# A change to a kernel

A Trainium2 kernel in raw Bass. Each change is traced through the code before it is run; then its result is given, and at the end why.

## The inputs

From the reference program:

~~~python
D_MODEL = 1024
BATCH = 1
SEQ = 2048
DEPTH = 1
DEC_BATCH = 1
DEC_SEQ = 64
PAST_LEN = 256
CHUNK = 64
N_META = 16
HEAD_DIM = 64
SWA_HEADS = 8
SWA_KV_HEADS = 2
SWA_GROUP = SWA_HEADS // SWA_KV_HEADS
WINDOW = 128
WINDOW_CHUNKS = WINDOW // CHUNK
DIFF_HEADS = 4
DIFF_V_DIM = 2 * HEAD_DIM
SWA_Q_W = SWA_HEADS * HEAD_DIM
SWA_KV_W = SWA_KV_HEADS * HEAD_DIM
DIFF_QK_W = DIFF_HEADS * 2 * HEAD_DIM
DIFF_V_W = DIFF_HEADS * DIFF_V_DIM
PROJ_W = SWA_Q_W + 2 * SWA_KV_W + 2 * DIFF_QK_W + DIFF_V_W
MIX_W = SWA_Q_W + DIFF_V_W
D_FF = -(-8 * D_MODEL // (3 * 256)) * 256
ROPE_THETA = 10000.0
NORM_EPS = 1e-6
Q_BLOCK = 128
ATTN_SCALE = HEAD_DIM ** -0.5
kernel_name = 'hymba_swa_sink_diff_attn_stream_step'
_drawn_inputs = setup_inputs
def setup_inputs(seed: int = 0) -> dict:
    key = jax.random.key(seed)
    ks = jax.random.split(key, 24)
    nrm = jax.random.normal
    f32 = jnp.float32
    swa_rows = min(WINDOW, PAST_LEN)
    return {
        'x_prompt': nrm(ks[0], (BATCH, SEQ, D_MODEL), f32),
        'x_sample': nrm(ks[1], (DEC_BATCH, DEC_SEQ, D_MODEL), f32),
        'cache_swa_k': nrm(ks[2], (DEPTH, DEC_BATCH, N_META + swa_rows, SWA_KV_HEADS, HEAD_DIM), f32),
        'cache_swa_v': nrm(ks[3], (DEPTH, DEC_BATCH, N_META + swa_rows, SWA_KV_HEADS, HEAD_DIM), f32),
        'cache_diff_k': nrm(ks[4], (DEPTH, DEC_BATCH, N_META + PAST_LEN, DIFF_HEADS, 2, HEAD_DIM), f32),
        'cache_diff_v': nrm(ks[5], (DEPTH, DEC_BATCH, N_META + PAST_LEN, DIFF_HEADS, DIFF_V_DIM), f32),
        'meta_tokens': nrm(ks[6], (N_META, D_MODEL), f32),
        'norm_mix_g': 1.0 + 0.02 * nrm(ks[7], (DEPTH, D_MODEL), f32),
        'w_in': nrm(ks[8], (DEPTH, D_MODEL, PROJ_W), f32) * D_MODEL ** -0.5,
        'attn_sinks': 0.5 * nrm(ks[9], (DEPTH, SWA_HEADS), f32),
        'lambda_q1': 0.1 * nrm(ks[10], (DEPTH, HEAD_DIM), f32),
        'lambda_k1': 0.1 * nrm(ks[11], (DEPTH, HEAD_DIM), f32),
        'lambda_q2': 0.1 * nrm(ks[12], (DEPTH, HEAD_DIM), f32),
        'lambda_k2': 0.1 * nrm(ks[13], (DEPTH, HEAD_DIM), f32),
        'subln_g': 1.0 + 0.02 * nrm(ks[14], (DEPTH, DIFF_V_DIM), f32),
        'w_out': nrm(ks[15], (DEPTH, MIX_W, D_MODEL), f32) * MIX_W ** -0.5,
        'norm_ffn_g': 1.0 + 0.02 * nrm(ks[16], (DEPTH, D_MODEL), f32),
        'w_gate': nrm(ks[17], (DEPTH, D_MODEL, D_FF), f32) * D_MODEL ** -0.5,
        'w_up': nrm(ks[18], (DEPTH, D_MODEL, D_FF), f32) * D_MODEL ** -0.5,
        'w_down': nrm(ks[19], (DEPTH, D_FF, D_MODEL), f32) * D_FF ** -0.5,
        'final_norm_g': 1.0 + 0.02 * nrm(ks[20], (D_MODEL,), f32),
    }
def setup_inputs(seed=0):
    import zlib
    import numpy as np
    out = dict(_drawn_inputs(seed))
    spreads = {}
    factors = {'attn_sinks': 26.12,
     'lambda_q1': 8.0,
     'subln_g': 5.259,
     'norm_ffn_g': 4.312,
     'final_norm_g': 8.667}
    for name, (base, spread) in spreads.items():
        noise = np.random.default_rng([zlib.crc32(name.encode()), seed]).standard_normal(out[name].shape)
        drawn = base * np.exp(spread * noise) if base else spread * noise
        out[name] = __import__('jax').numpy.asarray(drawn.astype(out[name].dtype))
    for name, factor in factors.items():
        out[name] = (out[name] * factor).astype(out[name].dtype)
    return out
~~~

## The kernel

This version passes the check below. Parts that the changes do not touch are left out, as marked.

~~~python
import math
from contextlib import ExitStack
import numpy as np
import concourse.bass as bass
from concourse import mybir
f32 = mybir.dt.float32
f16 = mybir.dt.float16
bf16 = mybir.dt.bfloat16
i32 = mybir.dt.int32
ACT = mybir.ActivationFunctionType
ALU = mybir.AluOpType
AX = mybir.AxisListType
RMAX = bass.bass_isa.ReduceOp.max
P = 128
# ... lines 15 to 17 left out
META = 16
DEC = 64
# ... lines 20 to 32 left out
NT = SEQ // P
# ... lines 34 to 159 left out
def phase_project(g, WH, WL, K1, VH, VL, MW):
    nc, dram = g.nc, g.dram
    with ExitStack() as ctx:
# ... lines 163 to 189 left out
        with nc.Block() as block:
            @block.sync
            def _(sp):
# ... lines 193 to 233 left out
                for n, (at, rows) in enumerate(((0, P), (P, P), (2 * P, META))):
                    sp.wait_ge(kv_hi, NTT + n)
                    sp.wait_ge(kv_lo, NTT + n)
                    for name, a, b in (("cache_diff_k", C_KD, C_VD), ("cache_diff_v", C_VD, PROJ)):
                        src = dram[name].rearrange("a b r h c d -> (a b r) (h c d)" if name[-1] == "k"
                                                   else "a b r h d -> (a b r) (h d)")
                        sp.dma_start(Z[0:rows, a:b], src[at:at + rows, :]).then_inc(cache_in, 16)
# ... lines 241 to 343 left out
            def _(act):
# ... lines 345 to 357 left out
                def values(i, k):
                    lo, hi = {1: (C_VA, C_QD), 4: (C_VD, 1920), 5: (1920, PROJ)}[k]
                    act.wait_ge(z_ok, 6 * i + k + 1)
                    if k < 5:
                        act.wait_ge(rot_mul, 5 * i + k + 1)
                    nc.scalar.activation(Z[:, lo:hi], ZP[k % 3][:, lo - 384 * k:hi - 384 * k], ACT.Copy,
                                         scale=col(S_ZI)).then_inc(v_ok, 1)
# ... lines 365 to 375 left out
                def step(i, b, first, last):
# ... lines 377 to 381 left out
                    values(i, 1)
# ... lines 383 to 386 left out
                    values(i, 4)
                    values(i, 5)
# ... lines 389 to 453 left out
    before = {0: {0: 1, 1: 1, 2: 2}, 1: {0: 2, 1: 3, 2: 3}}[b][w]
# ... lines 455 to 462 left out
def phase_window(g):
    nc, dram = g.nc, g.dram
    with ExitStack() as ctx:
# ... lines 466 to 499 left out
        s_ok, e_ok, pl_ok, av_ok, o_out, n_step = (
# ... lines 501 to 511 left out
        with nc.Block() as block:
# ... lines 513 to 552 left out
            def _(dve):
# ... lines 554 to 598 left out
                def normalise(i, b, j, first):
                    n0 = 6 * i + 3 * j
                    dve.wait_ge(av_ok, n0 + 3)
# ... lines 602 to 654 left out
            def _(act):
# ... lines 656 to 683 left out
                def exps(i, u, first):
                    S = SP[u % 3][:, :].rearrange("p (h n) -> p h n", h=GRP)
                    act.wait_ge(s_ok, 6 * i + u + 1)
                    if not first:
                        act.wait_ge(av_ok, 6 * i + u - 5)
                    parts = {0: ((slice(HD, HD + META), slice(0, P)),),
                             1: ((slice(HD, P), slice(0, HD)),),
                             2: ((slice(0, HD), slice(0, P)), (slice(HD, P), slice(HD, P)))}[u % 3]
                    for rows, q in parts:
                        nc.scalar.activation(PH[u][rows, :, q], S[rows, :, q], ACT.Exp, scale=SC[rows, S_SC:S_SC + 1])
                        last = nc.scalar.activation(PF[u][rows, :, q], S[rows, :, q], ACT.Exp, scale=SC[rows, S_SC:S_SC + 1])
                    last.then_inc(e_ok, 1)
# ... lines 696 to 699 left out
                exps(0, 0, True)
                exps(0, 1, True)
                def step(i, b, first, last):
                    if not last:
                        q_hi(i + 1, 1 - b)
                    exps(i, 2, first)
                    if not last:
                        q1T_out(i + 1, 1 - b)
                    exps(i, 3, first)
                    exps(i, 4, first)
                    exps(i, 5, first)
                    if not last:
                        q2T_out(i + 1, 1 - b)
                        sink_exps(i + 1, 1 - b)
                        exps(i + 1, 0, False)
                        exps(i + 1, 1, False)
                row_tiles(act, step)
            @block.tensor
            def _(pe):
# ... lines 719 to 730 left out
                        pe.wait_ge(q2_out, i)
                    for h in range(HS):
                        last = nc.tensor.transpose(TQ[:, h * P:(h + 1) * P], QH[:, h, :], g.ident[:, :])
                    last.then_inc(t1_ok, 1)
                def q2T(i):
                    pe.wait_ge(m_ok, i + 1)
                    pe.wait_ge(q1_out, i + 1)
                    for h in range(HS):
                        last = nc.tensor.transpose(TQ[0:HD + 2, h * P:(h + 1) * P], QL[:, h, :], g.ident[:, :])
                    last.then_inc(t2_ok, 1)
                def row_max(i, b, rounds=range(4)):
                    own, before, meta = key_tiles(i)
                    if 0 in rounds:
                        pe.wait_ge(q1_out, i + 1)
                    for r in rounds:
                        if not (isinstance(i, int) and i == 0 and r == 0):
                            pe.wait_ge(red_ok, 4 * i + r - 1)
                        for n in range(2):
                            h, o = 2 * r + n, 208 * n
                            k = SK[:, h // GRP, :]
                            for a, w, c in ((0, HD, before * P + HD), (HD, META, meta * P + HD), (HD + META, P, own * P)):
                                last = nc.tensor.matmul(MP[r % 2][:, o + a:o + a + w], Q1[b][:, h, :], k[:, bass.ds(c, w)],
                                                        start=True, stop=True)
                        last.then_inc(mx_ok, 1)
                def scores(i, b, u, first):
                    j = u // 3
                    if not first:
                        pe.wait_ge(e_ok, 6 * i + u - 2)
                    if u == 0:
                        pe.wait_ge(q2_out, i + 1)
                    t = unit_tile(i, u)
                    h = slice(GRP * j, GRP * j + GRP)
                    nc.tensor.matmul(SP[u % 3][:, :], SK[:, j, bass.ds(t * P, P)], Q1[b][:, h, :], start=True, stop=False)
                    nc.tensor.matmul(SP[u % 3][:, :], SK2[:, j, bass.ds(t * P, P)], Q2[b][:, h, :],
                                     start=False, stop=True).then_inc(s_ok, 1)
                def values(i, u, first):
                    j = u // 3
                    pe.wait_ge(pl_ok, 6 * i + u + 1)
                    if u % 3 == 0 and not first:
                        pe.wait_ge(o_out, 2 * i + j - 1)
                    t = unit_tile(i, u)
                    for h in range(GRP):
                        out = OP[j][:, h * SVW:(h + 1) * SVW]
                        lead = u % 3 == 0 and h == 0
                        nc.tensor.matmul(out, PH[u][:, h, :], vt(SVH, t, j), start=lead, stop=False, skip_group_check=True)
                        nc.tensor.matmul(out, PH[u][:, h, :], vt(SVL, t, j), start=False, stop=False, skip_group_check=True)
                        last = nc.tensor.matmul(out, PL[u][:, h, :], vt(SVH, t, j), start=False, stop=u % 3 == 2,
                                                skip_group_check=True)
                    last.then_inc(av_ok, 1)
                q1T(0)
                pe.wait_ge(k2_ok, 1)
                row_max(0, 0)
                q2T(0)
                scores(0, 0, 0, True)
                scores(0, 0, 1, True)
                def step(i, b, first, last):
                    for u in range(6):
                        if u < 4:
                            scores(i, b, u + 2, first and u + 2 < 3)
                        if not last:
                            if u == 5:
                                q2T(i + 1)
                                scores(i + 1, 1 - b, 0, False)
                            if u == 0:
                                q1T(i + 1)
                            if u == 2:
                                row_max(i + 1, 1 - b, (0, 1))
                            if u == 3:
                                row_max(i + 1, 1 - b, (2, 3))
                        values(i, u, first)
                    if not last:
                        scores(i + 1, 1 - b, 1, False)
                row_tiles(pe, step)
POOL_EVERY = 3
class Stage:
    def __init__(self, n, unit_base, piece_base, store_base, dve_base, pool_base):
        self.n, self.unit_base, self.piece_base, self.store_base = n, unit_base, piece_base, store_base
        self.dve_base, self.pool_base = dve_base, pool_base
        rows, every = slice(0, P), slice(0, 4 * P)
        if n < NT // 4:
# ... lines 811 to 817 stand in the diff
            for q in range(4):
                keys = (t0 + q + 1) * P
                k = -(-(keys + META) // 512)
                others = min(512 * (k - 1), keys - P)
                at = 0
                for m in range(k - 1):
                    w = min(512, others - at)
                    self.pieces.append((q, m, [(at, w)], w, w))
                    at += w
                self.pieces.append((q, k - 1, [(TS * P + DEC, META), (at, keys - at)], META + keys - at - CH,
                                    META + keys - at))
            self.slots = [1 + max(p[1] for p in self.pieces if p[0] == q) for q in range(4)]
        else:
            self.tile0, self.nq = TS, 1
            c = slice(0, P)
            self.units = [(NT + 1, "full0", 0, ((rows, c),)), (NT + 2, "full1", 0, ((rows, c),)),
                          (NT + 3, "cached", 0, ((slice(0, META), c),)), (TS, "new", 0, ((slice(0, DEC), c),))]
            self.pieces = [(0, 0, [((NT + 1) * P, PAST + META), (TS * P, DEC)], PAST + META + DEC, PAST + META + DEC)]
            self.slots = [1]
        self.U, self.NP = len(self.units), len(self.pieces)
        self.pool_lo = list(range(2, self.U - 4, POOL_EVERY))
        self.dve_lo = [u for u in range(self.U) if u not in self.pool_lo]
    def lo_count(self, h, c, u):
        by_pool = u in self.pool_lo
        mine, base = (self.pool_lo, self.pool_base) if by_pool else (self.dve_lo, self.dve_base)
        return by_pool, base + h * (2 * len(mine)) + (c * len(mine) + mine.index(u) + 1)
    def cols(self, u):
        return (self.nq - self.units[u][2]) * P
def phase_differential(g, K1, VH, VL):
    nc, dram = g.nc, g.dram
    stages, ub, pb, sb_, db, gb = [], 1, 1, 0, 1, 0
    for n in range(NT // 4 + 1):
        st = Stage(n, ub, pb, sb_, db, gb)
        stages.append(st)
        ub, pb, sb_ = ub + HC * st.U, pb + HC * st.NP, sb_ + HDIF
        db, gb = db + HC * len(st.dve_lo), gb + HC * len(st.pool_lo)
    with ExitStack() as ctx:
        K2 = g.sb("kT_hi_max", [HD + 2, HC, NKT * P], f16, ctx)
        QF = g.sb("dq_rows", [P, 4, HC * HD], f32, ctx)
        QH = [g.sb(f"dq_hi_hi{n}", [P, HC, P], f16, ctx) for n in range(2)]
        QL = g.sb("dq_lo_max", [P, 4, HC, HD + 2], f16, ctx)
# ... lines 859 to 865 stand in the diff
        MP_ = g.sb("drow_max_parts", [P, 4, HC, 5], f32, ctx)
        MX = g.sb("drow_max", [P, 4, HC], f32, ctx)
        RD = g.sb("dden", [P, 3, 4], f32, ctx)
        O1 = g.sb("dfirst", [P, 4, VD], f32, ctx)
        OD = [g.sb(f"ddiff{n}", [P, 4, VD], f32, ctx) for n in range(2)]
        SQ = g.sb("dsquares", [P, VD], bf16, ctx)
        RS = g.sb("dstats", [P, 4, 4], f32, ctx)
        CO = g.sb("dconsts", [P, 3, 4], f32, ctx)
        TQ = g.ps("dqT_ps", [P, HC * P], f16, ctx)
        MB = [g.ps("dmax_ps", [P, 512], f32, ctx), TQ[:, :].bitcast(f32)]
        SP = [g.ps(f"ds_ps{n}", [P, 512], f32, ctx) for n in range(2)]
        OP = [[g.ps(f"do_ps{c}{n}", [P, 512], f32, ctx) for n in range(2)] for c in range(2)]
        SC = g.SC
        col = lambda c: SC[:, c:c + 1]
        s = lambda n: g.sem("d_" + n)
        (q_in, zero_ok, k2_ok, qh_ok, ql_ok, t1_ok, t2_ok, q1_out, q2_out, mx_ok, red_ok, m_ok, m_step, s_ok,
         e_ok, pl_ok, av_ok, r_step, o_out, od_ok, sq_ok, rs_step, f_ok, const_ok) = (s(n) for n in (
             "q_in", "zero", "k2", "qh", "ql", "q1T", "q2T", "q1_out", "q2_out", "max_ps", "reduced", "max",
             "max_step", "scores", "exp", "p_lo", "av", "recip_step", "o_out", "diff", "squares", "stat_step", "normed",
             "consts"))
        stored = [s("stored0"), s("stored1")]
        pool_lo_ok = s("pool_p_lo")
        vt = lambda V, t, h: V[:, bass.ds((t * HDIF + h) * VW, VW)]
        kt = lambda K, h, c, t: K[:, :, :].rearrange("p h n -> p (h n)")[:, bass.ds((2 * h + c) * NKT * P + t * P, P)]
        q0 = [0, 4, 8, 12, 16, 17]
        def heads(eng, body):
            with eng.Fori(0, HDIF) as h:
                body(h)
        with nc.Block() as block:
            @block.sync
            def _(sp):
                def load(st):
                    if st.n > 0:
                        sp.wait_ge(ql_ok, q0[st.n])
                    r = st.tile0 * P
                    sp.dma_start(QF[:, 0:st.nq, :], g.scr[r:r + st.nq * P, C_QD:C_KD].rearrange("(q p) c -> p q c", p=P))\
                        .then_inc(q_in, 16)
                for x in range(2):
                    sp.sem_inc(stored[x], 16)
                load(stages[0])
                for st in stages:
                    if st.n + 1 < len(stages):
                        load(stages[st.n + 1])
                    with sp.Fori(0, HDIF // 2) as pair:
                        hh = pair * 2
                        for x in range(2):
                            c = sp.snap(HS * HD + (hh + x) * VD)
                            sp.wait_ge(f_ok, st.store_base + hh + x + 1)
                            r = st.tile0 * P
                            sp.dma_start(g.mix[r:r + st.nq * P, bass.ds(c, VD)].rearrange("(q p) c -> p q c", p=P),
                                         OD[x][:, 0:st.nq, :]).then_inc(stored[x], 16)
                for x in range(2):
                    sp.wait_ge(stored[x], 16 * (2 * len(stages) + 1))
            @block.gpsimd
            def _(pool):
                link = Chain(pool, zero_ok)
                link(nc.gpsimd.memset(K2[HD:HD + 2, :, :], MROW))
                for name in widths:
                    if name[:4] != "full":
                        for buf in (PF, PH, PL):
                            link(nc.gpsimd.memset(buf[name][:, :], 0.0))
                link(nc.gpsimd.memset(CO[:, 1, :], EPS))
                link(nc.gpsimd.memset(CO[:, 2, :], -0.5))
                pool.wait_ge(const_ok, 2)
                def pool_lo(st, h, c, u):
                    b = st.units[u][1]
                    w = st.cols(u)
                    pool.wait_ge(e_ok, st.unit_base + h * (2 * st.U) + (c * st.U + u + 1))
                    nc.gpsimd.tensor_tensor(PL[b][:, 0:w], PF[b][:, 0:w], PH[b][:, 0:w], ALU.subtract).then_inc(pool_lo_ok, 1)
                def finish(st, h, x):
                    n = st.store_base + h + x
                    nq = slice(0, st.nq)
                    pool.wait_ge(sq_ok, n + 1)
                    nc.gpsimd.tensor_tensor(RS[:, 1, nq], RS[:, 0, nq], CO[:, 0, nq], ALU.mult).then_inc(rs_step, 1)
                    pool.wait_ge(rs_step, 4 * n + 2)
                    nc.gpsimd.tensor_tensor(RS[:, 2, nq], RS[:, 1, nq], CO[:, 1, nq], ALU.add).then_inc(rs_step, 1)
                    pool.wait_ge(rs_step, 4 * n + 3)
                    nc.gpsimd.tensor_tensor(RS[:, 3, nq], RS[:, 2, nq], CO[:, 2, nq], ALU.pow).then_inc(rs_step, 1)
                    pool.wait_ge(rs_step, 4 * n + 4)
                    nc.gpsimd.tensor_tensor(RS[:, 2, nq], RS[:, 3, nq], g.AI4[:, nq], ALU.mult).then_inc(rs_step, 1)
# ... lines 946 to 949 left out
                for st in stages:
                    with pool.Fori(0, HDIF // 2) as pair:
                        hh = pair * 2
                        for x in range(2):
                            for c in range(2):
                                for u in range(st.U):
                                    if u in st.pool_lo:
                                        pool_lo(st, hh + x, c, u)
                                    if x and not c and u == min(SQUARE_LAG + 1, st.U - 1):
                                        finish(st, hh, 0)
                        finish(st, hh, 1)
            @block.vector
            def _(dve):
# ... lines 963 to 1001 left out
                    last.then_inc(m_ok, 1)
                def p_lo(st, h, c, u):
                    b = st.units[u][1]
                    w = st.cols(u)
                    dve.wait_ge(e_ok, st.unit_base + h * (2 * st.U) + (c * st.U + u + 1))
                    nc.vector.tensor_tensor(PL[b][:, 0:w], PF[b][:, 0:w], PH[b][:, 0:w], ALU.subtract).then_inc(pl_ok, 1)
                def normalise(st, h, c, x):
                    n = 2 * st.store_base + 2 * (h + x) + c
                    dve.wait_ge(av_ok, st.unit_base + (h + x) * (2 * st.U) + (c * st.U + st.U))
                    banks = 2 if st.nq == 4 else 1
                    per = min(2, st.nq)
                    O = [OP[c][k][:, 0:per * VW].rearrange("p (q e) -> p q e", q=per) for k in range(banks)]
                    for k in range(banks):
                        last = nc.vector.reciprocal(RD[:, 0, 2 * k:2 * k + per].unsqueeze(2), O[k][:, :, VD:VW])
                    last.then_inc(r_step, 1)
                    if c == 0:
                        dve.wait_ge(r_step, 3 * (st.store_base + h + x) + 1)
                        for k in range(banks):
                            r = RD[:, 0, 2 * k:2 * k + per].unsqueeze(2).broadcast_to([P, per, VD])
                            last = nc.vector.tensor_tensor(O1[:, 2 * k:2 * k + per, :], O[k][:, :, 0:VD], r, ALU.mult)
                        last.then_inc(o_out, 1)
                        return
                    dve.wait_ge(r_step, 3 * (st.store_base + h + x) + 2)
                    nc.vector.tensor_scalar(RD[:, 1, 0:st.nq], RD[:, 0, 0:st.nq], col(S_LAM), None, ALU.mult).then_inc(r_step, 1)
                    dve.wait_ge(r_step, 3 * (st.store_base + h + x) + 3)
                    dve.wait_ge(o_out, n + 1)
                    dve.wait_ge(stored[x], 16 * (2 * st.n + 1) + 8 * h)
                    for q in range(st.nq):
                        last = nc.vector.scalar_tensor_tensor(OD[x][:, q, :], O[q // 2][:, q % 2, 0:VD], RD[:, 1, q:q + 1],
                                                              O1[:, q, :], ALU.mult, ALU.add)
                    last.then_inc(o_out, 1)
                for sem in (pl_ok, red_ok, o_out):
                    dve.sem_inc(sem, 1)
                q_lo(stages[0])
                with dve.Fori(0, HDIF) as h:
                    for c in range(2):
                        for p in range(stages[0].NP):
                            reduce_piece(stages[0], h, c, p)
                maxima(stages[0])
                for st in stages:
                    nxt = stages[st.n + 1] if st.n + 1 < len(stages) else None
                    if nxt:
                        q_lo(nxt)
                    with dve.Fori(0, HDIF // 2) as pair:
                        hh = pair * 2
                        for x in range(2):
                            for c in range(2):
                                for u in range(st.U):
                                    if u not in st.pool_lo:
                                        p_lo(st, hh + x, c, u)
                                    if u == NORM_LAG and x + c:
                                        normalise(st, hh, 1 - c, x + c - 1)
                                    for p in pieces_after(st, nxt, u):
                                        reduce_piece(nxt, hh + x, c, p)
                        normalise(st, hh, 1, 1)
                    if nxt:
                        maxima(nxt)
            @block.scalar
            def _(act):
                def q_hi(st, q):
                    n = q0[st.n] + q
                    if q == 0:
                        act.wait_ge(q_in, 16 * (st.n + 1))
                    if n >= 2:
                        act.wait_ge(t1_ok, n - 1)
                        act.wait_ge(ql_ok, n - 1)
                    nc.scalar.activation(QH[n % 2][:, :, :].rearrange("p h (r d) -> p h r d", r=2),
                                         QF[:, q, :].rearrange("p (h d) -> p h d", h=HC).unsqueeze(2).broadcast_to([P, HC, 2, HD]),
                                         ACT.Copy, scale=col(S_A)).then_inc(qh_ok, 1)
                def q_prepare(st):
                    for q in range(st.nq):
                        q_hi(st, q)
                        if q:
                            q1T_out(st, q - 1)
                    q1T_out(st, st.nq - 1)
                def q1T_out(st, q):
                    act.wait_ge(t1_ok, q0[st.n] + q + 1)
                    nc.scalar.activation(Q1[st.n % 2][:, :, q * P:(q + 1) * P], TQ[:, :].rearrange("p (h n) -> p h n", h=HC),
                                         ACT.Copy).then_inc(q1_out, 1)
                def q2T_out(st, q):
                    act.wait_ge(t2_ok, q0[st.n] + q + 1)
                    nc.scalar.activation(Q2[:, :, q * P:(q + 1) * P], TQ[0:HD + 2, :].rearrange("p (h n) -> p h n", h=HC),
                                         ACT.Copy).then_inc(q2_out, 1)
                def exps(st, h, c, u):
# ... lines 1086 to 1092 stand in the diff
                        last = nc.scalar.activation(PF[b][rows, q], S[rows, q], ACT.Exp, scale=SC[rows, S_SC:S_SC + 1])
                    last.then_inc(e_ok, 1)
                def squares(st, h, c, x):
                    n = st.store_base + h + x
                    act.wait_ge(o_out, 2 * n + 3)
                    act.wait_ge(rs_step, 4 * n + 1)
                    for q in range(st.nq):
                        if q:
                            act.wait_ge(od_ok, sq_base(st) + (st.nq - 1) * (h + x) + q)
                        last = nc.scalar.activation(SQ[:, :], OD[x][:, q, :], ACT.Square, accum_out=RS[:, 0, q:q + 1])
                        if q < st.nq - 1:
                            last.then_inc(od_ok, 1)
                    last.then_inc(sq_ok, 1)
                act.sem_inc(e_ok, 1)
                q_prepare(stages[0])
                act.wait_ge(zero_ok, 24)
                for q in range(4):
                    q2T_out(stages[0], q)
                for st in stages:
                    nxt = stages[st.n + 1] if st.n + 1 < len(stages) else None
                    if nxt:
                        q_prepare(nxt)
                    with act.Fori(0, HDIF // 2) as pair:
                        hh = pair * 2
                        for x in range(2):
                            for c in range(2):
                                for u in range(st.U):
                                    exps(st, hh + x, c, u)
                                    if x and not c and u == min(SQUARE_LAG, st.U - 1):
                                        squares(st, hh, 1, 0)
                        squares(st, hh, 1, 1)
                    if nxt:
                        for q in range(nxt.nq):
                            q2T_out(nxt, q)
            @block.tensor
            def _(pe):
                def q1T(st, q):
                    n = q0[st.n] + q
                    pe.wait_ge(qh_ok, n + 1)
                    if n:
                        pe.wait_ge(q1_out, n)
                    if st.n >= 1 and q == 0:
                        pe.wait_ge(q2_out, q0[st.n])
                    for h in range(HC):
                        last = nc.tensor.transpose(TQ[:, h * P:(h + 1) * P], QH[n % 2][:, h, :], g.ident[:, :])
                    last.then_inc(t1_ok, 1)
                def q2T(st, q):
                    n = q0[st.n] + q
                    if q == 0:
                        pe.wait_ge(m_ok, st.n + 1)
                        pe.wait_ge(q1_out, q0[st.n + 1])
                    else:
                        pe.wait_ge(q2_out, n)
                    for h in range(HC):
                        last = nc.tensor.transpose(TQ[0:HD + 2, h * P:(h + 1) * P], QL[:, q, h, :], g.ident[:, :])
                    last.then_inc(t2_ok, 1)
                def q1_at(st, h, c, q, w):
                    return Q1[st.n % 2][:, :, :].rearrange("p h n -> p (h n)")[:, bass.ds((2 * h + c) * 4 * P + q * P, w)]
                def q2_at(h, c, q, w):
                    return Q2[:, :, :].rearrange("p h n -> p (h n)")[:, bass.ds((2 * h + c) * 4 * P + q * P, w)]
                def max_piece(st, h, c, p):
                    q, _, runs, _, _ = st.pieces[p]
                    B = MB[(c * st.NP + p) % 2]
                    pe.wait_ge(red_ok, st.piece_base + h * (2 * st.NP) + max(c * st.NP + p - 1, 1 - st.piece_base))
                    at = 0
                    K = K1[:, :, :].rearrange("p h n -> p (h n)")
                    for k0, w in runs:
                        last = nc.tensor.matmul(B[:, at:at + w], q1_at(st, h, c, q, P), K[:, bass.ds((2 * h + c) * NKT * P + k0, w)],
                                                start=True, stop=True)
                        at += w
                    last.then_inc(mx_ok, 1)
                def scores(st, h, idx):
                    e = st.unit_base + h * (2 * st.U) + max(idx - 1, 1 - st.unit_base)
                    h = h + idx // (2 * st.U)
                    c, u = divmod(idx % (2 * st.U), st.U)
                    t, _, q, _ = st.units[u]
                    w = st.cols(u)
                    pe.wait_ge(e_ok, e)
                    out = SP[idx % 2][:, 0:w]
                    nc.tensor.matmul(out, kt(K1, h, c, t), q1_at(st, h, c, q, w), start=True, stop=False)
                    nc.tensor.matmul(out, kt(K2, h, c, t), q2_at(h, c, q, w), start=False, stop=True).then_inc(s_ok, 1)
                def values(st, h, idx):
                    order = max(idx // st.U, 0 if st.n else 1)
                    o = 2 * st.store_base + 2 * h + order
                    by_pool, lo = st.lo_count(h, idx // st.U, idx % st.U)
                    h = h + idx // (2 * st.U)
                    c, u = divmod(idx % (2 * st.U), st.U)
                    t, b, q_first, _ = st.units[u]
                    pe.wait_ge(pool_lo_ok if by_pool else pl_ok, lo)
                    if u == 0:
                        pe.wait_ge(o_out, o)
                    for q in range(q_first, st.nq):
                        out = OP[c][q // 2][:, (q % 2) * VW:(q % 2 + 1) * VW]
                        ph, pl = (buf[b][:, (q - q_first) * P:(q - q_first + 1) * P] for buf in (PH, PL))
                        end = u == (st.U - st.nq + q if st.nq == 4 else st.U - 1)
                        nc.tensor.matmul(out, ph, vt(VH, t, h), start=u == 0 and q % 2 == 0, stop=False, skip_group_check=True)
                        nc.tensor.matmul(out, ph, vt(VL, t, h), start=False, stop=False, skip_group_check=True)
                        last = nc.tensor.matmul(out, pl, vt(VH, t, h), start=False, stop=end, skip_group_check=True)
                    last.then_inc(av_ok, 1)
                for sem in (s_ok, av_ok, mx_ok):
                    pe.sem_inc(sem, 1)
                for q in range(4):
                    q1T(stages[0], q)
                pe.wait_ge(q1_out, 4)
                with pe.Fori(0, HDIF) as h:
                    for c in range(2):
                        for p in range(stages[0].NP):
                            max_piece(stages[0], h, c, p)
                for q in range(4):
                    q2T(stages[0], q)
                pe.wait_ge(k2_ok, 1)
                for st in stages:
                    nxt = stages[st.n + 1] if st.n + 1 < len(stages) else None
                    if nxt:
                        for q in range(nxt.nq):
                            q1T(nxt, q)
                        pe.wait_ge(q1_out, q0[nxt.n + 1])
                    pe.wait_ge(q2_out, q0[st.n + 1])
                    with pe.Fori(0, HDIF // 2) as pair:
                        hh = pair * 2
                        scores(st, hh, 0)
                        scores(st, hh, 1)
                        for idx in range(4 * st.U):
                            x, c, u = idx // (2 * st.U), idx // st.U % 2, idx % st.U
                            if idx + 2 < 4 * st.U:
# ... lines 1218 to 1224 stand in the diff
NORM_LAG = 2
SQUARE_LAG = 4
def pieces_after(st, nxt, u):
    return range(u * nxt.NP // st.U, (u + 1) * nxt.NP // st.U) if nxt else ()
def sq_base(st):
    return 3 * HDIF * st.n
def phase_scales(g, WO, WOL, MW, GF):
    nc, dram = g.nc, g.dram
    with ExitStack() as ctx:
        W32 = g.sb("wout32", [P, KC, D], f32, ctx)
        SG = g.sb("gain_sub", [P, 1], f32, ctx)
        MK = g.sb("wout_max_by_chunk", [P, KC], f32, ctx)
        TI = g.sb("tmp_int2", [P, 1], i32, ctx)
        MA = g.sb("max_parts", [P, 4], f32, ctx)
        MB = g.sb("max_everywhere", [P, 4], f32, ctx)
        EX = g.sb("exponents", [P, 4], f32, ctx)
        s = lambda n: g.sem("o0_" + n)
        w_k = [s(f"chunk_in{k}") for k in range(KC)]
        small_in, local, everywhere, step, scales_ok, hi_ok = (
            s(n) for n in ("small_in", "max_local", "max_all", "dve_step", "scales", "hi"))
        SC = g.SC
        col = lambda c: SC[:, c:c + 1]
        with nc.Block() as block:
            @block.sync
            def _(sp):
                sp.dma_start(SG[:, :], dram["subln_g"]).then_inc(small_in, 16)
                sp.dma_start(GF[:, :], dram["norm_ffn_g"]).then_inc(small_in, 16)
                for k in range(KC):
                    sp.dma_start(W32[:, k, :], dram["w_out"][0, k * P:(k + 1) * P, :]).then_inc(w_k[k], 16)
            @block.gpsimd
            def _(pool):
                pool.wait_ge(local, 1)
                nc.gpsimd.partition_all_reduce(MB[:, :], MA[:, :], P, RMAX).then_inc(everywhere, 1)
            @block.vector
            def _(dve):
                link = Chain(dve, step)
                dve.wait_ge(small_in, 32)
                link(nc.vector.tensor_scalar(SG[:, :], SG[:, :], 1.0 - LAM_INIT, None, ALU.mult))
                mw = MW[:, :].rearrange("p (i w) -> p i w", w=3)
                link(nc.vector.tensor_reduce(MA[:, 1:2], mw[:, :, 0:2], AX.XY, ALU.max))
                link(nc.vector.tensor_reduce(MA[:, 2:3], mw[:, :, 2:3], AX.XY, ALU.max))
                link(nc.vector.tensor_reduce(MA[:, 3:4], GF[:, :], AX.X, ALU.max, apply_absolute_value=True))
                for k in range(KC):
                    dve.wait_ge(w_k[k], 16)
                    if k >= KC // 2:
                        link(nc.vector.tensor_scalar(W32[:, k, :], W32[:, k, :], SG[:, :], None, ALU.mult))
                    link(nc.vector.tensor_reduce(MK[:, k:k + 1], W32[:, k, :], AX.X, ALU.max, apply_absolute_value=True))
                nc.vector.tensor_reduce(MA[:, 0:1], MK[:, :], AX.X, ALU.max).then_inc(local, 1)
                dve.wait_ge(everywhere, 1)
                for n in range(4):
                    exponent(nc, link, EX[:, n:n + 1], TI[:, :], MB[:, n:n + 1])
                link(nc.vector.tensor_scalar(EX[:, :], EX[:, :], 30.0, 220.0, ALU.max, ALU.min))
                E_o, E_gu, E_d, E_g = (EX[:, n:n + 1] for n in range(4))
                pow2(nc, link, col(S_O), col(S_F0), col(S_T), TI[:, :], E_o, -1.0, 265.0)
                pow2(nc, link, col(S_OD), col(S_F2), col(S_T), TI[:, :], col(S_F0), -1.0, 245.0)
                link(nc.vector.tensor_tensor(col(S_F2), col(S_F0), col(S_F1), ALU.add))
                pow2(nc, link, col(S_OA), col(S_F2), col(S_T), TI[:, :], col(S_F2), -1.0, 381.0)
                link(nc.vector.tensor_tensor(col(S_F3), E_g, E_gu, ALU.add))
                pow2(nc, link, col(S_G), col(S_F4), col(S_T), TI[:, :], col(S_F3), -1.0, 393.0)
                pow2(nc, link, col(S_GI), col(S_F5), col(S_T), TI[:, :], col(S_F4), -1.0, 246.0)
                pow2(nc, link, col(S_ACT), col(S_F6), col(S_T), TI[:, :], col(S_F3), -2.0, 626.0)
                link(nc.vector.tensor_tensor(col(S_F5), col(S_F5), col(S_F6), ALU.add))
                pow2(nc, link, col(S_CU), col(S_F5), col(S_T), TI[:, :], col(S_F5), 1.0, -127.0)
                pow2(nc, link, col(S_D), col(S_F7), col(S_T), TI[:, :], E_d, -1.0, 266.0)
                link(nc.vector.tensor_tensor(col(S_F7), col(S_F7), col(S_F6), ALU.add))
                pow2(nc, link, col(S_YI), col(S_F7), col(S_T), TI[:, :], col(S_F7), -1.0, 381.0)
                nc.vector.tensor_scalar(GF[:, :], GF[:, :], col(S_G), None, ALU.mult).then_inc(scales_ok, 1)
                for k in range(KC):
                    dve.wait_ge(hi_ok, k + 1)
                    link(nc.vector.scalar_tensor_tensor(WOL[:, k, :], W32[:, k, :], col(S_O), WO[:, k, :],
                                                        ALU.mult, ALU.subtract))
            @block.scalar
            def _(act):
                act.wait_ge(scales_ok, 1)
                for k in range(KC):
                    nc.scalar.activation(WO[:, k, :], W32[:, k, :], ACT.Copy, scale=col(S_O)).then_inc(hi_ok, 1)
DSC = 512.0
def phase_output(g, WO, WOL, H, N2):
    nc, dram = g.nc, g.dram
    with ExitStack() as ctx:
# ... lines 1305 to 1478 left out
def phase_ffn(g, H, N2, GF):
    nc, dram = g.nc, g.dram
    with ExitStack() as ctx:
# ... lines 1482 to 1504 left out
        with nc.Block() as block:
# ... lines 1506 to 1517 left out
            def _(dve):
# ... lines 1519 to 1537 left out
                def add(i, t, n):
                    dve.wait_ge(y_ok, YS * i + 2 * t + n + 1)
                    rows = P if t < NT else DEC
                    at = t * D + n * 512
                    nc.vector.scalar_tensor_tensor(H[0:rows, at:at + 512], YP[(2 * t + n) % 4][0:rows, :], SC[0:rows, S_YI:S_YI + 1],
                                                   H[0:rows, at:at + 512], ALU.mult, ALU.add).then_inc(h_ok, 1)
# ... lines 1544 to 1594 left out
            def _(pe):
# ... lines 1596 to 1606 left out
                def down(i, t, n, bank, rows):
                    out = YP[bank][0:rows, :]
                    c = slice(n * 512, (n + 1) * 512)
                    for f in range(2):
                        ah, al = (A[:, f, bass.ds(t * P, rows)] for A in (AH, AL))
# ... lines 1612 to 1741 left out
def kernel(**inputs):
# ... lines 1743 to 1745 left out
    rows = [a["x_prompt"][0], a["x_sample"][0], a["meta_tokens"],
            np.zeros((NTT * P - SEQ - DEC - META, D), np.float32)]
    arrays = {"x": np.concatenate(rows, axis=0), "cos_sin": _tables(), "ident": np.eye(P, dtype=np.float16),
# ... lines 1749 to 1758 left out
    for n, shape, _ in _OUT:
# ... lines 1760 to 1763 left out
~~~

## The check

Each version is built for the chip and then run in the instruction-level simulator with its race detector on. The run must end, and the outputs must be finite and agree with the reference within bounds. A version can fail by a data race, a semaphore race, a deadlock, NaN or inf, wrong values, a read of memory that it has not written, or a refusal by the build. The simulator fills memory that was never written with NaN and refuses most reads of bytes that still belong to an earlier tile. The race detector takes semaphore waits and drains, with what follows from them, as order. Queue order serves between TensorE's matmuls and transposes, except in the row-tile case below; on another engine it does not order a compute instruction's write after an earlier compute instruction's read, whatever the distance. It also counts as data races, when nothing orders them, two engines on one PSUM bank and 32-partition quadrant, reads included; two matmuls from different row tiles of one tiling mode into one bank and quadrant; and two Pool instructions in which different Q7 cores both read or both write the same 16 partitions, the cores being counted from each operand's start partition. A wait on an engine's compute instruction covers its earlier compute instructions. Most reads of SBUF or PSUM bytes last written under another tensor's name are refused, padding included.

## Change 1, to the kernel above

~~~diff
--- before.py
+++ after.py
@@ -811,7 +811,7 @@
             t0 = 4 * n
             self.tile0, self.nq = t0, 4
             self.units = [(TS, "meta", 0, ((slice(DEC, DEC + META), every),))]
-            self.units += [(t, f"full{t % 3}", 0, ((rows, every),)) for t in range(t0)]
+            self.units += [(t, f"full{t % 4}", 0, ((rows, every),)) for t in range(t0)]
             self.units += [(t0 + j, f"diag{j}", j, ((slice(0, CH), slice(0, (4 - j) * P)),
                                                     (slice(CH, P), slice(CH, (4 - j) * P)))) for j in range(4)]
             self.pieces = []
@@ -859,7 +859,7 @@
         Q1 = [g.sb(f"dqT_hi_hi{n}", [P, HC, 4 * P], f16, ctx) for n in range(2)]
         Q2 = g.sb("dqT_lo_max", [HD + 2, HC, 4 * P], f16, ctx)
         widths = {"meta": 4 * P, "cached": P, "new": P}
-        widths |= {f"full{n}": 4 * P for n in range(3)} | {f"diag{j}": (4 - j) * P for j in range(4)}
+        widths |= {f"full{n}": 4 * P for n in range(4)} | {f"diag{j}": (4 - j) * P for j in range(4)}
         PF = {n: g.sb(f"dp_{n}", [P, w], f32, ctx) for n, w in widths.items()}
         PH = {n: g.sb(f"dp_hi_{n}", [P, w], f16, ctx) for n, w in widths.items()}
         PL = {n: g.sb(f"dp_lo_{n}", [P, w], f16, ctx) for n, w in widths.items()}
@@ -1086,7 +1086,7 @@
                     _, b, _, parts = st.units[u]
                     idx = c * st.U + u
                     act.wait_ge(s_ok, st.unit_base + h * (2 * st.U) + (idx + 1))
-                    act.wait_ge(av_ok, st.unit_base + h * (2 * st.U) + (max(idx - 2, 1 - st.unit_base)))
+                    act.wait_ge(av_ok, st.unit_base + h * (2 * st.U) + max(idx - 3, 1 - st.unit_base))
                     S = SP[idx % 2]
                     for rows, q in parts:
                         nc.scalar.activation(PH[b][rows, q], S[rows, q], ACT.Exp, scale=SC[rows, S_SC:S_SC + 1])
@@ -1218,7 +1218,9 @@
                                 scores(st, hh, idx + 2)
                             for p in pieces_after(st, nxt, u):
                                 max_piece(nxt, hh + x, c, p)
-                            values(st, hh, idx)
+                            if idx:
+                                values(st, hh, idx - 1)
+                        values(st, hh, 4 * st.U - 1)
                     if nxt:
                         for q in range(nxt.nq):
                             q2T(nxt, q)
~~~

### Trace

1. The diff in order.
 - `units`: full tiles take the names `full{t % 4}` in place of a rotation of three.
 - `widths`: one more name, `full3`, 512 columns, for PF (f32), PH and PL (f16).
 - `exps` (ScalarE): the `av_ok` wait drops from `idx - 2` to `idx - 3`, with the same floor `1 - st.unit_base`.
 - PE loop: `values` runs one unit later (`idx - 1`), and unit `4U-1` follows the loop, still inside the pair `Fori`. PSUM OP, SP and the semaphores `av_ok`, `e_ok` are involved.

2. Space. `full3` adds 512·(4+2+2) = 4096 bytes per partition. With 20 key tiles and VW = 129 (both inferred from indices), the printed tensors give: K1 and K2 81920, VH and VL 41280, QF 8192, QH 4096, QL 4224, Q1 16384, Q2 8192, the P buffers 32768, the rest about 7300. That is about 204400 against the 212992 that the Trainium skill's SBUF page calls usable. Small persistent tensors are in left-out lines. No overflow shows.

3. Is `full3` written before it is read? `exps` writes PF and PH over all rows and columns (`((rows, every),)`), and `p_lo` or `pool_lo` writes PL before `values` reads it. The zero memset is needed only for names that do not start with "full". That closes.

4. Reuse distance. `av_ok` starts at 1, and values of unit g (counted within the stage) brings it to unit_base + g + 1. The new wait unit_base + g - 3 therefore covers values through g - 4. Full tiles repeat a name every 4 units. Stage 0 repeats names every U = 5, and the last stage (full0, full1, cached, new) every U = 4. Each reuse of PF, PH or PL is at distance 4 or more, so the lower wait does cover the buffers.

5. Does the floor in that wait agree with the later `values`? In stage 0, `unit_base` is 1, so the wait is `1 + h * 10 + max(idx - 3, 0)`; U is meta plus four diag units, 5. Here `idx = c * st.U + u` restarts at 0 for every head.
 - h = 0: idx 0 to 3 wait for 1, met by `pe.sem_inc`. idx 4 waits for 2 (values 0), and idx 9 for 7 (values 5).
 - h = 1, idx 0 (unit 10): 1 + 10 + 0 = 11, so values 0 to 9 must all be done. The floor removes the slack of 3 at this head boundary.

6. PE, first pair trip, hh = 0. At loop idx the order is `scores(st, hh, idx + 2)`, then the `max_piece` calls, then `values(st, hh, idx - 1)`.
 - idx 0: scores 2 waits `e_ok` for 1 + max(1, 0) = 2, that is exps 0; no values.
 - idx 5: scores 7 needs exps 5, whose `av_ok` target is 3, so values 1; values 0 to 3 are already issued. Clear.
 - idx 9: scores 11 needs exps 9, target 7, values 5; values 0 to 7 are issued. Then values 8 follows.
 - idx 10: scores 12 waits `e_ok` for 1 + 11 = 12. `e_ok` starts at 1 through `act.sem_inc(e_ok, 1)`, and exps 0 to 9 bring it to 11. So exps 10 must finish.

7. Can exps 10 run? It needs `av_ok` 11. Values 0 to 8 bring it to 1 + 9 = 10. Values 9 is the `idx - 1` of loop idx 10, behind scores 12 in the PE stream. PE waits for exps 10, ScalarE waits for values 9, and values 9 sits behind the waiting PE instruction. No other printed line increments `av_ok`, and only `exps` and the initial increment raise `e_ok`. The cycle is closed.

8. Was this absent in the old order? At loop idx 9 it issued scores 11 (exps 9), then values 9, before scores 12. Unit 10's target of 11 was therefore met. The new delay of one unit turns the floor into a cycle.

9. Other places before that point. `values` 5 waits `o_out` 1, the initial value; `values` 10 is not reached. `normalise` for c = 0 needs values 0 to 4, which arrive by loop idx 5. `pool_lo` is empty in stage 0 (`range(2, 1, 3)`). SP bank reuse still follows `e_ok`. Nothing printed fails earlier.

10. Forecast: the buffer rotation is consistent, but the stage 0 wait at the first head boundary blocks PE and ScalarE on each other, on every schedule, at unit 10. A deadlock is expected. A space overflow from unseen tensors is the only lesser rival.

Verdict before the run: it deadlocks (chance of passing: 3 in 100).

### Result

The version deadlocked.

~~~text
DeadlockException: Deadlock detected!
simulate(): machine quiescent with 9 timeline(s) still parked — deadlock:
  Core 0: ACT waits for PE, PE waits for ACT.
  The program has branches, so an instruction said to be still to come may never run.
  Core 0: ACT is stuck at I-8288 (Activation, kernel.py:1092): d_av (Sem116) is 10 and must be >= 11. PE I-10356 (Matmult, kernel.py:1190) adds 1 on each pass of its loop, and PE is stuck in that loop at I-21905; 191 more instructions would add to it.
  Core 0: PE is stuck at I-21905 (FusedRegOps, just before kernel.py:1172): d_exp (Sem114) is 11 and must be >= 12. ACT I-8207 (Activation, kernel.py:1093) adds 1 on each pass of its loop, and ACT is stuck in that loop at I-8288; 191 more instructions would add to it.
  Core 0: PL is stuck at I-4372 (TensorTensor, kernel.py:939): d_squares (Sem120) is 0 and must be >= 1. ACT I-8346 (Activation, kernel.py:1102) would add 1, but comes 34 instructions after I-8288, where ACT is stuck; 9 more instructions would add to it.
  Core 0: DVE is stuck at I-5325 (TensorTensor, kernel.py:1007): d_exp (Sem114) is 11 and must be >= 12. ACT I-8207 (Activation, kernel.py:1093) adds 1 on each pass of its loop, and ACT is stuck in that loop at I-8288; 191 more instructions would add to it.
  Core 0: 
~~~

## Trying a fix

Steps 5 to 7 found this fault. ScalarE's d_av, 10 against 11, is unit 10's floored target; PE's d_exp, 11 against 12, is scores 12, ahead of values 9. DVE waits on the same exp, Pool on later squares. The message's tail is cut. The index in `exps` must run over the pair, as in `scores`.

~~~diff
--- before.py
+++ after.py
@@ -1083,7 +1083,7 @@
                     nc.scalar.activation(Q2[:, :, q * P:(q + 1) * P], TQ[0:HD + 2, :].rearrange("p (h n) -> p h n", h=HC),
                                          ACT.Copy).then_inc(q2_out, 1)
-                def exps(st, h, c, u):
+                def exps(st, h, x, c, u):
                     _, b, _, parts = st.units[u]
-                    idx = c * st.U + u
+                    idx = (2 * x + c) * st.U + u
                     act.wait_ge(s_ok, st.unit_base + h * (2 * st.U) + (idx + 1))
                     act.wait_ge(av_ok, st.unit_base + h * (2 * st.U) + max(idx - 3, 1 - st.unit_base))
@@ -1118,5 +1118,5 @@
                             for c in range(2):
                                 for u in range(st.U):
-                                    exps(st, hh + x, c, u)
+                                    exps(st, hh, x, c, u)
                                     if x and not c and u == min(SQUARE_LAG, st.U - 1):
                                         squares(st, hh, 1, 0)
~~~

Unit 10 now waits for `av_ok` 1 + 7 = 8, values 6, and PE has issued values 0 to 8. The `s_ok` targets and the parity of `SP[idx % 2]` are unchanged, since `2 * st.U` is even. At a pair start the floor still asks for values 19, which precede the next trip. Names repeat at distance 4 or more, which each target covers. The remaining risk is a later fault in unseen lines or on another semaphore. Chance of passing: 90 in 100.

The patched version passed the check.

The patch cures the fault: the run shows no deadlock and no race, though it was not run on a chip. All of change 1 stays, and no order is added. In stage 0 the floor still removes the slack at later pair starts. "must run over the pair" is too strong: starting `unit_base` at 4, with `s_ok`, `av_ok` and `e_ok` raised to match, would also unbind the floor; no run tested that.

## Why change 1 failed

The rule, from the code and the message: two in-order queues must not each hold the increment that the other awaits behind its own wait. The kernel before the change has the same floor, but there values 9 preceded scores 12. Later stages have `unit_base` above 3, so the floor does not bind. A chip would hang too (not run); the Trainium skill's hang page names unsatisfiable semaphore waits.

The trace in hindsight. The forecast was right. Steps 5 to 7 decided it, and they hold. Step 2 rested on inferred sizes and on left-out persistent tensors; the version was built and ran, which settles the space doubt. Step 9's claim that nothing printed fails earlier holds, since the Pool and DVE stalls wait on ACT. Step 4's reuse distances are supported by the patched version, which keeps `idx - 3` and passed with the race detector on.

To carry over. When a consumer on an in-order queue is moved later, recompute every wait at the head and pair boundaries, where a `max` floor or a restarting index can remove the slack, and check that the awaited instruction is not queued behind the instruction that waits.
